# A change to a kernel

A Trainium2 kernel in Tile. Each change is traced through the code before it is run; then its result is given, and at the end why.

## The inputs

From the reference program:

~~~python
D_MODEL = 2048
BATCH = 1
SEQ = 512
DEPTH = 2
HEAD_DIM = 128
H_FOX = 6
H_DSA = 6
H_MEM = 4
D_FOX = H_FOX * HEAD_DIM
D_DSA = H_DSA * HEAD_DIM
D_MEMG = H_MEM * HEAD_DIM
D_MIX = D_FOX + D_DSA + D_MEMG
IDX_HEADS = 16
IDX_DIM = 64
INDEX_TOPK = 256
N_MEM = 256
Q_BLOCK = 128
ROPE_THETA = 10000.0
LN_EPS = 1e-5
ALPHA = (2 * DEPTH) ** 0.25
BETA = (8 * DEPTH) ** -0.25
NEG = -1e30
SPLITS = (
    D_FOX, D_FOX, D_FOX, D_FOX, H_FOX,
    D_DSA, D_DSA, D_DSA, D_DSA,
    IDX_HEADS * IDX_DIM, IDX_DIM, IDX_HEADS,
    D_MEMG, D_MEMG,
)
N_IN = sum(SPLITS)
kernel_name = "hybrid_fox_dsa_memory_deepnorm"
_drawn_inputs = setup_inputs
def setup_inputs(seed: int = 0) -> dict:
    key = jax.random.key(seed)
    ks = jax.random.split(key, 8)
    x = jax.random.normal(ks[0], (BATCH, SEQ, D_MODEL), jnp.float32)
    mem = jax.random.normal(ks[1], (BATCH, N_MEM, D_MODEL), jnp.float32)
    w_in = jax.random.normal(ks[2], (DEPTH, D_MODEL, N_IN), jnp.float32) * D_MODEL ** -0.5
    b_forget = 3.0 + 0.5 * jax.random.normal(ks[3], (DEPTH, H_FOX), jnp.float32)
    w_mem_kv = jax.random.normal(ks[4], (DEPTH, D_MODEL, 2 * D_MEMG), jnp.float32) * D_MODEL ** -0.5
    w_out = jax.random.normal(ks[5], (DEPTH, D_MIX, D_MODEL), jnp.float32) * (D_MIX ** -0.5) * BETA
    ln_gain = 1.0 + 0.05 * jax.random.normal(ks[6], (DEPTH, D_MODEL), jnp.float32)
    ln_bias = 0.02 * jax.random.normal(ks[7], (DEPTH, D_MODEL), jnp.float32)
    return {"x": x, "mem": mem, "w_in": w_in, "b_forget": b_forget, "w_mem_kv": w_mem_kv,
            "w_out": w_out, "ln_gain": ln_gain, "ln_bias": ln_bias}
def setup_inputs(seed=0):
    import zlib
    import numpy as np
    out = dict(_drawn_inputs(seed))
    spreads = {}
    factors = {'mem': 3.724, 'b_forget': 22.944, 'w_mem_kv': 3.653}
    for name, (base, spread) in spreads.items():
        noise = np.random.default_rng([zlib.crc32(name.encode()), seed]).standard_normal(out[name].shape)
        drawn = base * np.exp(spread * noise) if base else spread * noise
        out[name] = __import__('jax').numpy.asarray(drawn.astype(out[name].dtype))
    for name, factor in factors.items():
        out[name] = (out[name] * factor).astype(out[name].dtype)
    return out
~~~

## The kernel

This version passes the check below. Parts that the changes do not touch are left out, as marked.

~~~python
import math
from contextlib import ExitStack
import numpy as np
import concourse.bass as bass
import concourse.tile as tile
from concourse import mybir
from concourse._compat import with_exitstack
from concourse.masks import make_identity
F32 = mybir.dt.float32
F32R = mybir.dt.float32r
AF = mybir.ActivationFunctionType
ALU = mybir.AluOpType
AX = mybir.AxisListType
P = 128
DM = 2048
SEQ = 512
NMEM = 256
DEPTH = 2
KT = DM // P
HD = 128
H_FOX, H_DSA, H_MEM = 6, 6, 4
NH = H_FOX + H_DSA + H_MEM
IDX_HEADS, IDX_DIM = 16, 64
TOPK = 128
THETA = 10000.0
LN_EPS = 1e-5
ALPHA = (2 * DEPTH) ** 0.25
NEG = -1e30
TAKEN = -3e38
SCALE = HD ** -0.5
FQ, FK, FV, FG, FL = 0, 768, 1536, 2304, 3072
DQ, DK, DV, DG = 3078, 3846, 4614, 5382
IQ, IK, IW, MQ, MG = 6150, 7174, 7238, 7254, 7766
PACK = {0: (0, 0, 128), 1: (1, 0, 256), 2: (0, 128, 384), 3: (2, 0, 512)}
BANK_W = (512, 256, 512)
PT_PACK = {0: (0, 0), 1: (1, 0), 3: (1, 384), 2: (2, 0)}
PT_W = (512, 512, 256)
HEADS = (("f", 0), ("f", 4), ("f", 5), ("f", 1), ("d", 0), ("d", 1), ("f", 2), ("d", 2), ("d", 3),
         ("f", 3), ("d", 4), ("d", 5))
EARLY = 4
HEAD_CHUNKS = ([(c, h) for h in range(EARLY, H_FOX) for c in ("fq", "fk")]
               + [(c, h) for h in range(H_DSA) for c in ("dq", "dk")])
def head_number(key):
    return key[1] + {"f": 0, "d": H_FOX, "m": H_FOX + H_DSA}[key[0]]
OUT_GROUPS = ((12, 13, 14, 15), *(tuple(head_number(k) for k in HEADS[i:i + 4]) for i in (0, 4, 8)))
ORDER = [n for g in OUT_GROUPS for n in g]
PRODUCTS = {
    "P1": ("a", "A11", (0, 0), ((0, 0, 1), (0, 1, -1))),
    "P7": ("a", "S3", "T3", ((1, 1, -1),)),
    "Q4": ("a", "A22", "T4", ((1, 0, 1),)),
    "P2": ("b", "A12", (1, 0), ((0, 0, 1),)),
    "Q6": ("c", "S2", "T2", ((1, 0, -1),)),
    "Q5": ("c", "S1", "T1", ((1, 1, 1),)),
    "Q3": ("c", "S4", (1, 1), ((0, 1, 1),)),
}
OUT_ORDER = (("P1", 0), ("P1", 1), ("P7", 0), ("P7", 1), ("Q6", 0), ("Q6", 1), ("Q4", 0), ("Q4", 1),
             ("Q5", 0), ("Q5", 1), ("P2", 0), ("Q3", 0), ("P2", 1), ("Q3", 1))
PAIRS = 4
VALUES, GATES = 2, 5
VAL_FIRST = (("P1", 0), ("P1", 1), ("P7", 0), ("P7", 1), ("P2", 0), ("Q6", 0), ("Q6", 1), ("P2", 1),
             ("Q4", 0), ("Q4", 1))
VAL_SECOND = (("Q5", 0), ("Q5", 1), ("Q3", 0), ("Q3", 1))
VAL_CHAIN = {"P1": "d", "P7": "a", "Q6": "a", "Q4": "a", "P2": "b", "Q5": "c", "Q3": "c"}
VAL_OPENS = ("P1", "P7", "P2", "Q5")
VAL_ENDS = ("P1", "Q4", "P2", "Q3")
GROWN = {"Q6": ("P7", (0, 0)), "Q4": ("Q6", (1, 0))}
def layer_chunks(l):
    out = [("small", l, 0, None)]
    for j in range(8):
        out.append(("iq", l, j, IQ + j * P))
    for j in range(H_MEM):
        out += [("mq", l, j, MQ + j * HD), ("mg", l, j, MG + j * HD)]
    out += [("val", l, j, g) for j in range(2 * PAIRS) for g in range(4)]
    for h in range(EARLY, H_FOX):
        out += [("fq", l, h, FQ + h * HD), ("fk", l, h, FK + h * HD)]
    for h in range(H_DSA):
        out += [("dq", l, h, DQ + h * HD), ("dk", l, h, DK + h * HD)]
    for dc in range(4):
        for g in range(4):
            out.append(("out", l, dc, g))
    return out
def all_chunks():
    out = []
    for l in range(DEPTH):
        out += [("mv", l, 0, g) for g in range(4)]
        out += [("mk", l, j, j * HD) for j in range(H_MEM)]
        out += layer_chunks(l)
    return out
def stream():
    wall = all_chunks()
    where = {c: i for i, c in enumerate(wall)}
    out = []
    def product(kind, l, name, pair, gs=(0, 1)):
        right = PRODUCTS[name][2]
        for g in gs:
            if kind == "val" and name in GROWN:
                of, step = GROWN[name]
                src = ("grown", (of, where[kind, l, 2 * pair + step[1], 2 * step[0] + g]))
            elif isinstance(right, str):
                src = ("sum", (kind, l, right, pair, g))
            else:
                src = ("wall", where[kind, l, 2 * pair + right[1], 2 * right[0] + g])
            out.append(({"val": "vs"}.get(kind, kind), l, (name, pair), g, src))
    for i, c in enumerate(wall):
        kind, l, j = c[:3]
        if kind == "out":
            if c == ("out", l, 0, 0):
                for name, pair in OUT_ORDER:
                    product("out", l, name, pair)
        elif kind == "val":
            if c == ("val", l, 0, 0):
                for order in (VAL_FIRST, VAL_SECOND):
                    for pair in range(PAIRS):
                        for name, g in order:
                            product("val", l, name, pair, (g,))
        else:
            out.append((*c, ("wall", i)))
    return out
def value_columns(j):
    c = [np.arange(b, b + EARLY * HD) for b in (FQ, FK)]
    for starts in ({"f": FV, "d": DV}, {"f": FG, "d": DG}):
        c += [np.arange(HD) + starts[k] + h * HD for k, h in HEADS]
    c = np.concatenate(c)
    return c[j * 512:(j + 1) * 512]
def small_columns():
    c = np.zeros(P, np.int64)
    c[0:64] = np.arange(IK, IK + 64)
    c[64:96] = np.tile(np.arange(IW, IW + 16), 2)
    c[96:128] = np.resize(np.arange(FL, FL + H_FOX), 32)
    return c
@with_exitstack
def kernel_body(
    ctx: ExitStack,
    tc: tile.TileContext,
    wall: bass.AP,
    xt_in: bass.AP,
    x_in: bass.AP,
    memt_in: bass.AP,
    bf_in: bass.AP,
    gain: bass.AP,
    bias: bass.AP,
    gcol_in: bass.AP,
    tabs_in: bass.AP,
    out: bass.AP,
):
    nc = tc.nc
    consts = ctx.enter_context(tc.tile_pool(name="consts", bufs=1))
    raws = ctx.enter_context(tc.tile_pool(name="raws", bufs=3))
    whl = ctx.enter_context(tc.tile_pool(name="whl", bufs=4))
    slots = ctx.enter_context(tc.tile_pool(name="slots", bufs=71))
    tiny = ctx.enter_context(tc.tile_pool(name="tiny", bufs=3))
    psum = ctx.enter_context(tc.tile_pool(name="psum", bufs=8, space=bass.MemoryType.PSUM))
    dram = ctx.enter_context(tc.tile_pool(name="dram", bufs=1, space=bass.MemoryType.DRAM))
    ctx.enter_context(tc.manual_schedule())
    count = [0]
    def uid(name):
        count[0] += 1
        return f"{name}_{count[0]}"
    def slot(name, dt=F32, w=512):
        return slots.tile([P, w], dt, tag="s", name=uid(name))
    def bank(name):
        return psum.tile([P, 512], F32, tag="b", name=uid(name))
    def small(name, w, bufs=3):
        return tiny.tile([P, w], F32, tag=name, name=uid(name), bufs=bufs)
    def split(src, hi, lo):
        nc.scalar.activation(hi, src, AF.Copy)
        nc.vector.tensor_tensor(lo, src, hi.bitcast(F32), op=ALU.subtract)
    def product(ps, a, b, start, stop, more=False):
        (ah, al), (bh, bl) = a, b
        nc.tensor.matmul(ps, ah, bh, start=start, stop=False, skip_group_check=more)
        nc.tensor.matmul(ps, ah, bl, start=False, stop=False, skip_group_check=more)
        nc.tensor.matmul(ps, al, bh, start=False, stop=stop, skip_group_check=more)
    chunks = stream()
    raw, parts = {}, {}
    sums = {}
    grows = {}
    place = {c[:4]: i for i, c in enumerate(chunks)}
    for i, (kind, l, j, g, (how, key)) in enumerate(chunks):
        if how == "grown":
            grows[place[kind, l, (key[0], j[1]), g]] = i
    def load_w(i, pieces=1):
        if i < len(chunks) and chunks[i][4][0] != "grown":
            raw[i] = raws.tile([P, DM], F32, tag="raw", name=uid("raw"))
            w = DM // pieces
            kind, key = chunks[i][4]
            src = wall[key] if kind == "wall" else sums[key]
            for c in range(pieces):
                nc.sync.dma_start(raw[i][:, c * w:(c + 1) * w], src[:, c * w:(c + 1) * w])
                if i < 3 and c * 2 % pieces == 0:
                    load_mem(2 * i + c * 2 // pieces)
    def grow_w(i):
        if i in grows:
            n = grows[i]
            nc.gpsimd.dma_start(raw[n], wall[chunks[n][4][1][1]], accum_op=ALU.add,
                                max_dma_last_dim=4 * DM)
    def last_half(i):
        return i >= len(chunks) - 4
    def split_w(n, pieces=1, between=None):
        i, h = divmod(n, 2)
        if i < len(chunks):
            if last_half(i) and n < 2 * len(chunks) - 3:
                parts[n] = []
                for c in range(2):
                    hi, lo = slot("wh", F32R), slot("wl", F32R)
                    split(raw[i][:, h * 1024 + c * 512:h * 1024 + (c + 1) * 512], hi, lo)
                    parts[n].append((hi, lo))
                return
            hi = whl.tile([P, DM // 2], F32R, tag="whi", name=uid("whi"))
            lo = whl.tile([P, DM // 2], F32R, tag="wlo", name=uid("wlo"))
            w = DM // 2 // pieces
            for c in range(pieces):
                r = slice(c * w, (c + 1) * w)
                split(raw[i][:, h * 1024 + c * w:h * 1024 + (c + 1) * w], hi[:, r], lo[:, r])
                if between and c == 0:
                    between()
            parts[n] = (hi, lo)
            if last_half(i):
                parts[n] = [(hi[:, c:c + 512], lo[:, c:c + 512]) for c in (0, 512)]
            if h:
                t = raw.pop(i)
                if i in grows:
                    raw[grows[i]] = t
    mem_raw = {}
    def load_mem(j):
        mem_raw[j] = slot("memraw")
        nc.sync.dma_start(mem_raw[j], memt_in[:, j * 512:(j + 1) * 512])
    memT = {}
    def split_mem(j):
        hi, lo = slot("memh", F32R), slot("meml", F32R)
        split(mem_raw.pop(j), hi, lo)
        memT[j] = (hi, lo)
    xT = {}
    x_raw = {}
    def load_xt(k):
        x_raw[k] = slot("xraw")
        nc.sync.dma_start(x_raw[k], xt_in[:, k * 512:(k + 1) * 512])
    def split_x(k):
        hi, lo = slot("xh", F32R), slot("xl", F32R)
        split(x_raw.pop(k), hi, lo)
        xT[k] = (hi, lo)
    load_w(0, 4)
    load_w(1, 2)
    load_w(2, 2)
    load_mem(6)
    load_mem(7)
    ident = consts.tile([P, P], F32, name="ident")
    make_identity(nc, ident)
    warm = psum.tile([P, 512], F32, tag="b", name="warm")
    for n in range(18):
        nc.tensor.transpose(warm[:, (n % 4) * P:(n % 4 + 1) * P], ident, ident)
    mhalf = consts.tile([P, 1], F32, name="mhalf")
    nc.gpsimd.memset(mhalf, -0.5)
    tabs = consts.tile([P, 2, SEQ], F32, name="tabs")
    cos_d, sin_d = (tabs[:, i, :] for i in range(2))
    gcol = consts.tile([P, 2, KT], F32, name="gcol")
    bfc = consts.tile([P, DEPTH], F32, name="bfc")
    def load_tables():
        nc.sync.dma_start(bfc[96:96 + H_FOX, :], bf_in)
        nc.sync.dma_start(gcol.rearrange("p a b -> p (a b)"), gcol_in)
        nc.sync.dma_start(tabs.rearrange("p a b -> p (a b)"), tabs_in[:, :2 * SEQ])
    index_tabs = []
    def load_index_tables():
        for c in (2, 3):
            index_tabs.append(slot("tab"))
            nc.sync.dma_start(index_tabs[-1], tabs_in[:, c * SEQ:(c + 1) * SEQ])
# ... lines 266 to 269 left out
    def pool_waits():
        mark, seen = small("mark", 1), small("seen", 1)
        nc.vector.tensor_copy(mark, mhalf)
        nc.gpsimd.tensor_tensor(seen, mark, mhalf, op=ALU.mult)
    SUM_STEPS = {"T1": ((0, 0), (0, 1)), "T3": ((0, 1), (1, 1)), "T2": ("T1", (1, 1)),
                 "T4": ("T2", (1, 0))}
    def block(kind, l, pair, g, step):
        return wall[where[kind, l, 2 * pair + step[1], 2 * step[0] + g]]
    def add_weights(key, src):
        nc.gpsimd.dma_start(sums[key], src, accum_op=ALU.add, max_dma_last_dim=4 * DM)
    def weight_sums(kind, l, names, pairs):
        for name in names:
            for n, step in enumerate(SUM_STEPS[name]):
                for pair in pairs:
                    for g in range(2):
                        key = (kind, l, name, pair, g)
                        if isinstance(step, str):
                            src = sums[kind, l, step, pair, g]
                        else:
                            src = block(kind, l, pair, g, step)
                        if now[1] != "values":
# ... lines 291 to 293 left out
                        else:
                            sums[key] = dram.tile([P, DM], F32, name=uid("sum"))
                            nc.gpsimd.dma_start(sums[key], src)
                        yield
    def paced(gen, steps=2):
        n = 0
        for _ in gen:
            n += 1
            while now[1] == "kv":
                yield 1
            yield {"mem": 1, "heads": 1, "out": 3, "index": 1 + now[0]}.get(now[1], steps)
    def all_sums():
        for l in range(DEPTH):
            yield from paced(weight_sums("val", l, ("T3", "T1"), range(PAIRS)))
            while now != (l, "heads"):
                yield 1
            yield from paced(weight_sums("out", l, ("T3", "T1", "T2", "T4"), range(2)))
    crow_d = [dram.tile([H_FOX, SEQ], F32, name=f"crow{l}") for l in range(DEPTH)]
    v_d = {j: dram.tile([SEQ, 512], F32, name=f"v{j}") for j in range(2 * PAIRS)}
    x1_d = dram.tile([SEQ, DM], F32, name="x1")
    active = []
    now = (0, "index")
    before = []
    def begin(gen, wait=0, last=False, whole=False, but=None):
        active.append([wait, gen, last, whole, but])
    def tick(kind=None, half=False):
        for a in sorted(active, key=lambda a: a[2]):
            if half and a[3] or kind and a[4] == kind:
                continue
            if a[0] > 0:
                a[0] -= 1
                continue
            try:
                a[0] = (next(a[1]) or 1) - 1
            except StopIteration:
                active.remove(a)
    def run_all():
        while active:
            tick()
# ... lines 333 to 335 left out
    def gate(key, ps):
        t = slot("tanh")
        nc.scalar.activation(t, ps, AF.Tanh, scale=0.5)
        nc.vector.scalar_tensor_tensor(t, t, 1.0, ps, op0=ALU.add, op1=ALU.mult)
        gates[key] = t
    def heads_out(n, key, po):
        at = ORDER.index(n)
        kh, i, e = at // 8, at % 8 // 2, at % 2
        g = gates.pop(key)
        for t in range(2):
            if e == 0:
                ys[kh, t, i] = slot("y")
            c = slice(t * 256, (t + 1) * 256)
            nc.vector.scalar_tensor_tensor(ys[kh, t, i][:, e * 256:(e + 1) * 256], po[:, c], 0.5,
                                           g[:, c], op0=ALU.mult, op1=ALU.mult)
# ... lines 351 to 391 left out
    def rope(ps, cos, sin, pairs, rows, name):
        t1, t2 = slot(name), slot(name)
        nc.vector.tensor_tensor(t1[:rows], ps[:rows], cos[:rows], op=ALU.mult)
        for a, b, n in pairs:
            nc.vector.tensor_tensor(t2[a:a + n], ps[b:b + n], sin[b:b + n], op=ALU.mult)
        nc.vector.tensor_tensor(t1[:rows], t1[:rows], t2[:rows], op=ALU.add)
        return t1
    def index_rope(ps, rows, first, eng):
        t1, t2 = slot("rope"), slot("rope")
        cos_i, sin_i = index_tabs
        c = slice(first, SEQ)
        for a, b, n in QUARTERS[:rows // 32]:
            nc.scalar.activation(t2[a:a + n, c], ps[b:b + n, c], AF.Copy)
        nc.vector.tensor_tensor(t1[:rows, c], ps[:rows, c], cos_i[:rows, c], op=ALU.mult)
        nc.vector.tensor_tensor(t2[:rows, c], t2[:rows, c], sin_i[:rows, c], op=ALU.mult)
        eng.tensor_tensor(t1[:rows, c], t1[:rows, c], t2[:rows, c], op=ALU.subtract)
        return t1
    HALVES = ((0, 64, 64), (64, 0, 64))
    QUARTERS = ((0, 32, 32), (32, 0, 32), (64, 96, 32), (96, 64, 32))
    idx = {}
    forget = {}
    def small_work(l, sm):
# ... lines 414 to 427 left out
        yield 1
        nc.vector.tensor_scalar(d, e, 2.0, None, op0=ALU.add)
        nc.vector.reciprocal(d, d)
        nc.vector.tensor_tensor(s, e, d, op=ALU.mult)
        nc.vector.tensor_tensor(s2, s, s, op=ALU.mult)
        nc.vector.tensor_scalar(q, s2, 1.0 / 17, None, op0=ALU.mult)
        for n in (15, 13, 11, 9, 7, 5, 3):
            nc.vector.scalar_tensor_tensor(q, q, 1.0 / n, s2, op0=ALU.add, op1=ALU.mult)
            if n == 11:
                yield 1
        nc.vector.scalar_tensor_tensor(q, q, 1.0, s, op0=ALU.add, op1=ALU.mult)
        nc.vector.tensor_scalar(x, x, 0.0, None, op0=ALU.min)
        nc.vector.scalar_tensor_tensor(q, q, -2.0, x, op0=ALU.mult, op1=ALU.add)
        yield 2
        tp = bank("lft")
        for qb in range(4):
            nc.tensor.transpose(tp[:H_FOX, qb * P:(qb + 1) * P],
                                q[:, qb * H_FOX:(qb + 1) * H_FOX], ident)
        r = slice(0, H_FOX)
        ones, crow = slot("ones"), slot("crow")
        nc.gpsimd.memset(ones[r], 1.0)
        nc.vector.tensor_tensor_scan(crow[r], ones[r], tp[r], 0.0, op0=ALU.mult, op1=ALU.add)
        nc.gpsimd.dma_start(crow_d[l], crow[r])
        yield 3
        tp = bank("cqt")
        for qb in range(4):
            nc.tensor.transpose(tp[:, qb * H_FOX:(qb + 1) * H_FOX],
                                crow[r, qb * P:(qb + 1) * P], ident[r, r])
        cq = small("cq", w, bufs=2)
        nc.scalar.activation(cq, tp[:, :w], AF.Copy, scale=1 / SCALE)
        forget["cq"] = cq
    cks, biases = {}, {}
    def load_ck(l, h):
        cks[h] = slot("ck")
        nc.sync.dma_start(cks[h], bass.AP(tensor=crow_d[l].tensor, offset=crow_d[l].offset + h * SEQ,
                                          ap=[[0, P], [1, SEQ]]))
    def forget_bias(l, h):
        ck = cks.pop(h)
        bt = biases[h] = [slot("bt", w=w) for w in BANK_W]
        for qb in range(4):
            b, off, w = PACK[qb]
            c = qb * H_FOX + h
            nc.gpsimd.tensor_scalar(bt[b][:, off:off + w], ck[:, :w], -1 / SCALE,
                                    forget["cq"][:, c:c + 1], op0=ALU.mult, op1=ALU.add)
            d = bt[b][:, off + w - P:off + w]
            nc.gpsimd.affine_select(out=d, in_=d, compare_op=ALU.is_ge, fill=NEG, base=0,
                                    pattern=[[-1, P]], channel_multiplier=1)
        yield 1
    def index_scores(l):
# ... lines 477 to 479 left out
        for h in range(IDX_HEADS):
            st = idx.pop(("q", h))
            ps = [bank("ix") for _ in range(3)]
            for qb in (1, 2, 3):
# ... lines 484 to 487 left out
            for qb in (1, 2, 3):
# ... lines 489 to 493 left out
                if h == 0:
                    nc.vector.tensor_scalar(a, rel, wq, None, op0=ALU.mult)
                else:
                    nc.vector.scalar_tensor_tensor(a, rel, wq, a, op0=ALU.mult, op1=ALU.add)
            yield 1
        a0 = acc[0][:, 0:P]
        nc.gpsimd.memset(a0, 0.0)
        nc.gpsimd.affine_select(out=a0, in_=a0, compare_op=ALU.is_ge, fill=NEG, base=0,
                                pattern=[[-1, P]], channel_multiplier=1)
        for qb in (1, 2, 3):
            b, off, w = PACK[qb]
            d = acc[b][:, off + w - P:off + w]
            nc.gpsimd.affine_select(out=d, in_=d, compare_op=ALU.is_ge, fill=NEG, base=0,
                                    pattern=[[-1, P]], channel_multiplier=1)
        masks[l] = acc
    def top_keys(l):
        acc = masks[l]
        for qb in (1, 2, 3):
# ... lines 512 to 520 left out
            nc.vector.tensor_scalar(a, a, TAKEN / 2, NEG, op0=ALU.is_gt, op1=ALU.mult)
        chosen.add(l)
    def attend(l, kind, h):
        key = (kind, h)
        if kind == "f":
            bt = pr = biases.pop(h)
        q, k = qs.pop(key), ks.pop(key)
        ps = [bank("s") for _ in range(3)]
        for qb in (3, 1, 0, 2):
# ... lines 530 to 532 left out
        if kind == "d":
            assert l in chosen
            bt = masks[l]
            pr = [slot("pr", w=w) for w in BANK_W]
        nm, sums, rec = small("nm", 4), small("sums", 4), small("rec", 4)
        for qb in (3, 1, 0, 2):
            b, off, w = PACK[qb]
            c = slice(off, off + w)
            nc.vector.tensor_tensor_reduce(pr[b][:, c], ps[b][:, c], bt[b][:, c], -SCALE, -TAKEN,
                                           ALU.add, ALU.min, nm[:, qb:qb + 1])
        for qb in (3, 1, 0, 2):
            b, off, w = PACK[qb]
            nc.scalar.activation(pr[b][:, off:off + w], pr[b][:, off:off + w], AF.Exp,
                                 bias=nm[:, qb:qb + 1], scale=-1.0, accum_out=sums[:, qb:qb + 1])
        def probabilities():
            nc.vector.reciprocal(rec, sums)
            for qb in (3, 1, 0, 2):
                b, off, w = PACK[qb]
                nc.scalar.activation(pr[b][:, off:off + w], pr[b][:, off:off + w], AF.Copy,
                                     scale=rec[:, qb:qb + 1])
        before.append(probabilities)
        n = HEADS.index(key)
        load_head(("g", key), GATES + n // 4, n % 4)
        load_head(("v", key), VALUES + n // 4, n % 4)
        yield 2
        tp = [bank("pt") for _ in range(3)]
        for kt in range(4):
            tb, toff = PT_PACK[kt]
            for qb in range(kt, 4):
                b, off, w = PACK[qb]
                nc.tensor.transpose(tp[tb][:, toff + (qb - kt) * P:toff + (qb - kt + 1) * P],
                                    pr[b][:, off + kt * P:off + (kt + 1) * P], ident)
        pt = []
        for b in range(3):
            w = PT_W[b]
            if w == 512:
                hi, lo = slot("pth", F32R), slot("ptl", F32R)
            else:
                both = slot("pthl", F32R)
                hi, lo = both[:, :w], both[:, w:]
            split(tp[b][:, :w], hi, lo)
            pt.append((hi, lo))
        yield 1
        gate(key, turned(("g", key), "gt"))
        v = slot("vh", F32R), slot("vl", F32R)
        split(vraw.pop(("v", key)), *v)
        yield 1
        po = bank("po")
# ... lines 581 to 586 left out
    def operand(name, i, y):
        left[name, i] = slot("yh", F32R), slot("yl", F32R)
        split(y, *left[name, i])
    def early_operands():
        for i in range(4):
            operand("A11", i, ys[0, 0, i])
            if i % 2:
                yield 1
        yield 1
        for i in range(4):
            operand("S3", i, ys[0, 1, i])
            yield 2
    def first_difference(i):
        a, b = ys[0, 0, i], ys[0, 1, i]
        nc.vector.tensor_tensor(b, a, b, op=ALU.subtract)
    def late_operands():
        for i in range(4):
            t = ys.pop((0, 1, i))
            nc.vector.tensor_tensor(t, t, ys[1, 1, i], op=ALU.add)
            ys["S2", i] = t
            yield 1
            operand("S2", i, t)
            yield 1
        for i in range(4):
            operand("A22", i, ys.pop((1, 1, i)))
            yield 1
        for i in range(4):
            t = ys.pop((0, 0, i))
            nc.vector.tensor_tensor(t, t, ys["S2", i], op=ALU.subtract)
            operand("S1", i, t)
            yield 1
        for i in range(4):
            operand("A12", i, ys[1, 0, i])
            t = ys.pop((1, 0, i))
            nc.vector.tensor_tensor(t, t, ys.pop(("S2", i)), op=ALU.subtract)
            yield 1
            operand("S4", i, t)
            yield 1
    vx, vleft, vraw = {}, {}, {}
    def x_block(t, kh, i, e, part):
        return xT[8 * kh + 2 * i + e][part].bitcast(F32)[:, t * 256:(t + 1) * 256]
    def val_sum(name, i, terms, into=None):
        sums = {t: vx.get((t, i), into) for t, _, _ in terms if isinstance(t, str)}
        dst = vx[name, i] = into or slot("vx")
        for e in range(2):
            d = dst[:, e * 256:(e + 1) * 256]
            halves = [sums[t][:, e * 256:(e + 1) * 256] if isinstance(t, str)
                      else x_block(*t, i, e, h) for t, h, _ in terms]
            acc, signs = halves[0], [op for _, _, op in terms]
            for x, op in zip(halves[1:], signs[1:]):
                nc.vector.tensor_tensor(d, acc, x, op=op)
                acc = d
    def val_hi(name, i):
        hi, lo = vleft[name, i] = slot("vxh", F32R), slot("vxl", F32R)
        nc.scalar.activation(hi, vx[name, i], AF.Copy)
    def val_lo(name, i):
        hi, lo = vleft[name, i]
        nc.vector.tensor_tensor(lo, vx.pop((name, i)), hi.bitcast(F32), op=ALU.subtract)
    def val_operands():
        add, sub = ALU.add, ALU.subtract
        a11, a12, a21, a22 = (0, 0), (0, 1), (1, 0), (1, 1)
        for i in range(4):
            val_sum("S3", i, ((a11, 0, add), (a21, 0, sub), (a11, 1, add), (a21, 1, sub)))
            yield 1
        for i in range(4):
            val_hi("S3", i)
            val_sum("S2", i, (("S3", 0, add), (a22, 0, add), (a22, 1, add)))
            yield 1
            val_lo("S3", i)
            yield 1
        for i in range(4):
            hi, lo = vleft["S2", i] = slot("vxh", F32R), slot("vxl", F32R)
            nc.scalar.activation(hi, vx["S2", i], AF.Copy, scale=-1.0)
            yield 1
            nc.vector.scalar_tensor_tensor(lo, vx["S2", i], -1.0, hi.bitcast(F32),
                                           op0=ALU.mult, op1=ALU.subtract)
        yield from wait_for("P7")
        making.append("S1")
        for n in range(9):
            if n < 4:
                val_sum("S1", n, ((a11, 0, add), ("S2", 0, sub), (a11, 1, add)))
            elif n < 8:
                val_sum("S4", n - 4, ((a12, 0, add), ("S2", 0, sub), (a12, 1, add)),
                        vx.pop(("S2", n - 4)))
            yield 1
            if n == 4:
                yield from wait_for("Q6")
            if n:
                name, i = (("S1", n - 1), ("S4", n - 5))[n > 4]
                val_lo(name, i)
            if n < 8:
                val_hi(*(("S1", n), ("S4", n - 4))[n > 3])
# ... lines 679 to 681 left out
    def wait_for(name):
        while name not in val_done:
            yield 1
    def val_left(name, i, e, st):
        if name in ("A11", "A12", "A22"):
            t, kh = int(name[1]) - 1, int(name[2]) - 1
            c = t * 256 + st * P
            return tuple(a[:, c:c + P] for a in xT[8 * kh + 2 * i + e])
        c = e * 256 + st * P
        return tuple(a[:, c:c + P] for a in vleft[name, i])
    def val_out(name, pair, ps):
        if pair == PAIRS - 1:
            val_done.append(name)
            for k in [k for k in vleft if k[0] == PRODUCTS[name][1]]:
                del vleft[k]
        j = 2 * pair
        for st in range(2):
            m1, m7 = ("M1", pair, st), ("M7", pair, st)
            if name in ("P1", "P7"):
                d = vraw[m1 if name == "P1" else m7] = slot("vraw")
                nc.scalar.activation(d, ps[st], AF.Copy)
            elif name == "P2":
                d = slot("vraw")
                nc.vector.tensor_tensor(d, ps[st], vraw[m1], op=ALU.add)
                begin(store_v(d, (j, st)), 1)
            elif name == "Q6":
                d, e = slot("vraw"), vraw.pop(m7)
                nc.vector.scalar_tensor_tensor(d, ps[st], -1.0, vraw[m1], op0=ALU.mult,
                                               op1=ALU.subtract)
                nc.vector.tensor_tensor(e, e, d, op=ALU.add)
                begin(store_v(d, (j + 1, 2 + st)), 1)
                begin(store_v(e, (j + 1, st)), 1)
            elif name == "Q4":
                d = vraw.pop(m1)
                nc.vector.tensor_tensor(d, d, ps[st], op=ALU.add)
                begin(store_v(d, (j, 2 + st)), 1)
            else:
                d = slot("vraw")
                nc.scalar.activation(d, ps[st], AF.Copy)
                begin(store_v(d, (j + 1, st + 2 * (name == "Q5")), True), 1)
    stored = {}
    def store_v(t, key, add=False):
        stored[key] = stored.get(key, 0) + 1
        j, st = key
        to = v_d[j][st * P:(st + 1) * P, :]
        if add:
            nc.gpsimd.dma_start(to, t, accum_op=ALU.add)
        else:
            nc.gpsimd.dma_start(to, t)
        yield 1
    def load_head(key, j, c):
        assert all(stored[j, st] == 1 + j % 2 for st in range(4))
        t = vraw[key] = slot("vraw")
        nc.sync.dma_start(t.rearrange("p (s c) -> p s c", s=4),
                          v_d[j].rearrange("(s p) c -> p s c", s=4)[:, :, c * HD:(c + 1) * HD])
    def turned(key, name):
        t = vraw.pop(key)
        tp = bank(name)
        for st in range(4):
            nc.tensor.transpose(tp[:, st * P:(st + 1) * P], t[:, st * P:(st + 1) * P], ident)
        return tp
    def load_qk(h):
        for j in range(2):
            load_head(("qk"[j], h), j, h)
    def qk_head(h):
        for name, to in (("q", qs), ("k", ks)):
            tp = turned((name, h), "qk")
            hi, lo = slot("qh", F32R), slot("ql", F32R)
            split(tp, hi, lo)
            to["f", h] = (hi, lo)
            yield 1
    z, stats = {}, {}
    def load_res(l, st, dc):
        z[st, dc] = slot("z")
        src = x_in if l == 0 else x1_d
        nc.gpsimd.dma_start(z[st, dc], src[st * P:(st + 1) * P, dc * 512:(dc + 1) * 512])
    def norm_stats(st):
        mv, rs = small("mv", 2, bufs=4), small("rs", 1, bufs=4)
        nc.vector.bn_aggr(mv, stats.pop(st).rearrange("p (a b) -> p a b", a=8))
        nc.vector.tensor_scalar(rs, mv[:, 1:2], LN_EPS, None, op0=ALU.add)
        nc.gpsimd.tensor_tensor(rs, rs, mhalf, op=ALU.pow)
        return mv, rs
    rows = {}
    def load_row(l, c, eng):
        for name, src in (("g", gain), ("b", bias)):
            t = rows[name, c] = slot("row")
            eng.dma_start(t, bass.AP(tensor=src.tensor, offset=src.offset + l * DM + c * 512,
                                     ap=[[0, P], [1, 512]]))
    def load_rows(l):
        for c in range(4):
            load_row(l, c, nc.gpsimd)
    def normalise(st, c, mv, rs):
        nc.vector.tensor_scalar(z[st, c], z[st, c], mv[:, 0:1], rs, op0=ALU.subtract, op1=ALU.mult)
    def next_x():
        ms = [norm_stats(st) for st in range(4)]
        for c in range(4):
            for st in range(4):
                normalise(st, c, *ms[st])
            yield 1
        for k in range(KT):
            c, o = divmod(k, 4)
            tp = bank("xt")
            for st in range(4):
                nc.tensor.transpose(tp[:, st * P:(st + 1) * P], z[st, c][:, o * P:(o + 1) * P], ident)
            xf, hi, lo = slot("xf"), slot("xh", F32R), slot("xl", F32R)
            nc.scalar.activation(xf, tp, AF.Identity, bias=gcol[:, 1, k:k + 1],
                                 scale=gcol[:, 0, k:k + 1])
            nc.scalar.activation(hi, xf, AF.Copy)
            eng = nc.gpsimd if k % 2 else nc.vector
            eng.tensor_tensor(lo, xf, hi.bitcast(F32), op=ALU.subtract)
            xT[k] = (hi, lo)
            if k % 2:
                yield 1
        for c in range(4):
            for st in range(4):
                nc.gpsimd.dma_start(x1_d[st * P:(st + 1) * P, c * 512:(c + 1) * 512], z.pop((st, c)))
                if st % 2:
                    yield 1
    def residual_rows(l):
        tiles = [(st, c) for c in range(4) for st in range(4)]
        t = {}
        for n in range(len(tiles) + 1):
            if n:
                st, c = tiles[n - 1]
                d = t.pop(n - 1)
                nc.vector.tensor_tensor(d, d, rows["g", c], op=ALU.mult)
                nc.vector.tensor_tensor(d, d, rows["b", c], op=ALU.add)
                nc.gpsimd.dma_start(x1_d[st * P:(st + 1) * P, c * 512:(c + 1) * 512], d)
                if st == 3:
                    del rows["g", c], rows["b", c]
            if n < len(tiles):
                st, c = tiles[n]
                if st == 0:
                    load_row(l - 1, c, nc.sync)
                t[n] = slot("z")
                nc.sync.dma_start(t[n], x1_d[st * P:(st + 1) * P, c * 512:(c + 1) * 512])
            yield 2
    terms = {}
    def residual(st, dc, ps, sign=1, c=slice(0, 512), last=False):
        t = z[st, dc][:, c]
        op = ALU.add if sign > 0 else ALU.subtract
        if (st, dc) not in terms:
            terms[st, dc] = True
            nc.vector.scalar_tensor_tensor(t, t, ALPHA, ps, op0=ALU.mult, op1=op)
        else:
            nc.vector.tensor_tensor(t, t, ps, op=op)
        if last:
            if st not in stats:
                stats[st] = small("stats", 8 * 6, bufs=4)
            for e in range(c.start // 256, c.stop // 256):
                o = 6 * (2 * dc + e)
                nc.vector.bn_stats(stats[st][:, o:o + 6], z[st, dc][:, e * 256:(e + 1) * 256])
    def bias_rows(st):
        nc.gpsimd.dma_start(out[st * P:(st + 1) * P, :],
                            bass.AP(tensor=bias.tensor, offset=bias.offset + (DEPTH - 1) * DM,
                                    ap=[[0, P], [1, DM]]))
    def finish(st):
        mv, rs = norm_stats(st)
        nmr = small("nmr", 1)
        nc.vector.tensor_scalar(nmr, mv[:, 0:1], rs, -1.0, op0=ALU.mult, op1=ALU.mult)
        for c in range(4):
            yield 1
            t = z.pop((st, c))
            nc.scalar.activation(t, t, AF.Identity, bias=nmr, scale=rs)
            nc.vector.tensor_tensor(t, t, rows["g", c], op=ALU.mult)
            nc.gpsimd.dma_start(out[st * P:(st + 1) * P, c * 512:(c + 1) * 512], t,
                                accum_op=ALU.add)
    def finish_at_once(st):
        mv, rs = norm_stats(st)
        t = [z.pop((st, c)) for c in range(4)]
        for n in range(6):
            if n < 4:
                nc.vector.scalar_tensor_tensor(t[n], t[n], mv[:, 0:1], rows["g", n],
                                               op0=ALU.subtract, op1=ALU.mult)
            if n > 1:
                c = n - 2
                nc.vector.scalar_tensor_tensor(t[c], t[c], rs, rows["b", c], op0=ALU.mult,
                                               op1=ALU.add)
                nc.sync.dma_start(out[st * P:(st + 1) * P, c * 512:(c + 1) * 512], t[c])
    out_ps, chains, kept = {}, {}, []
    RES_LOADS = {0: [(st, dc) for dc in (0, 1) for st in (0, 1)],
                 1: [(st, dc) for dc in (2, 3) for st in (0, 1)], 2: [(2, 1), (3, 1)],
                 3: [(2, 3), (3, 3)], 4: [(2, 0), (3, 0)], 5: [(2, 2), (3, 2)]}
    def rows_product(ps, st, some, start, stop, more=False, c=slice(0, 512)):
        for k, (y, e, w) in enumerate(some):
            r = slice(e * 256 + st * P, e * 256 + (st + 1) * P)
            product(ps[:, c], tuple(a[:, r] for a in y), tuple(a[:, c] for a in w),
                    start and k == 0, stop and k == len(some) - 1, more)
    def weight_cols(n, kk):
        return tuple(a[:, kk * P:(kk + 1) * P] for a in parts[n])
    first = {l: min(i for i, c in enumerate(chunks) if c[1] == l) for l in range(DEPTH)}
    for i, (kind, l, j, col, _) in enumerate(chunks):
        late = last_half(i)
        if kind == "out":
            step = OUT_ORDER.index(j)
            name, pair = j
            chain, aname, _, targets = PRODUCTS[name]
            opens = name in ("P1", "P2", "Q6")
            if col == 0:
                if opens:
# ... lines 882 to 892 left out
                if opens:
                    chains[VAL_CHAIN[name], pair] = [bank("v"), bank("v")]
            zs = chains[VAL_CHAIN[name], pair]
        elif kind == "mv":
            if col == 0:
                out_ps = {m: bank("v") for m in range(2)}
        else:
            ps = bank("c")
        for h in range(2):
            n = 2 * i + h
            if h == 0 and i > 0:
                grow_w(i)
                load_w(i + 2)
                if 2 <= i < 6:
                    for k in range(4 * i - 8, 4 * i - 4):
                        load_xt(k)
                elif i == 7:
                    load_tables()
            if n < 6:
                split_mem(n + 2)
            split_w(n + 3)
            for k in range(2 * n - 20, 2 * n - 18) if n < 16 else range(12, 16) if n == 16 else ():
                if k >= 0:
                    split_x(k)
            if kind == "out" and late:
                for e, w in enumerate(parts[n]):
                    kept.append((left[aname, 2 * col + h], e, w))
                    rows_product(zs[0], 0, kept[-1:], len(kept) == 1, h == col == e == 1, not opens)
                if h == col == 1:
                    residual(0, (2, 3)[name == "Q3"], zs[0], last=True)
                if len(kept) == 16:
                    finish_at_once(0)
                    rows_product(chains["b", 1][1], 1, kept[:8], True, True)
                    residual(1, 2, chains["b", 1][1], last=True)
                    for c in (0, 256):
                        ps = bank("z")
                        c = slice(c, c + 256)
                        rows_product(ps, 1, kept[8:], True, True, c=c)
                        residual(1, 3, ps[:, c], 1, c, True)
                    finish_at_once(1)
            elif kind == "out":
                for st in range(2):
                    for e in range(2):
                        r = slice(e * 256 + st * P, e * 256 + (st + 1) * P)
                        product(zs[st], tuple(a[:, r] for a in left[aname, 2 * col + h]),
                                tuple(a[:, e * 512:(e + 1) * 512] for a in parts[n]),
                                opens and col == h == e == 0,
                                col == h == e == 1, not opens)
            elif kind == "vs":
                for st in range(2):
                    for e in range(2):
                        product(zs[st], val_left(aname, 2 * col + h, e, st),
                                tuple(a[:, e * 512:(e + 1) * 512] for a in parts[n]),
                                opens and col == h == e == 0, col == h == e == 1, not opens)
            elif kind == "mv":
                for m in range(2):
# ... lines 949 to 954 left out
            elif kind == "mk":
                for kk in range(8):
# ... lines 957 to 959 left out
                    product(ps[:, :256], weight_cols(n, kk), tuple(a[:, c:c + 256] for a in m),
                            k == 0, k == KT - 1)
            else:
                cols = slice(P if kind == "iq" else 0, SEQ)
                for kk in range(8):
                    k = 8 * h + kk
                    product(ps[:, cols], weight_cols(n, kk), tuple(a[:, cols] for a in xT[k]),
                            k == 0, k == KT - 1)
            del parts[n]
            if h == 0:
                while before:
                    before.pop(0)()
                tick(kind, kind in ("out", "vs"))
        while before:
            before.pop(0)()
        if kind == "mk":
            t = slot("kmem", F32R)
            split(ps[:, :256], t[:, 0:256], t[:, 256:512])
            kmem[l, j] = t
            if j == 3:
                load_index_tables()
        elif kind == "mv" and col == 3:
            vmem[l] = []
            for m in range(2):
# ... lines 984 to 986 left out
        elif kind in ("mq", "fq", "fk"):
            hi, lo = slot("qh", F32R), slot("ql", F32R)
            split(ps, hi, lo)
            (ks if kind == "fk" else qs)[kind[0], j] = (hi, lo)
        elif kind in ("dq", "dk"):
            t = rope(ps, cos_d, sin_d, HALVES, P, "rope")
            hi, lo = slot("qh", F32R), slot("ql", F32R)
            split(t, hi, lo)
            (ks if kind == "dk" else qs)["d", j] = (hi, lo)
        elif kind == "mg":
            gate(("m", j), ps)
        elif kind == "vs":
            if col == 1:
                val_out(name, pair, zs)
                if name in VAL_ENDS:
                    del chains[VAL_CHAIN[name], pair], zs
        elif kind == "small":
            sm = slot("sm")
            nc.scalar.activation(sm, ps, AF.Copy)
            r = slice(96, 96 + H_FOX)
            nc.scalar.activation(sm[r], ps[r], AF.Identity, bias=bfc[r, l:l + 1])
            t = index_rope(ps, 64, 0, nc.vector)
# ... lines 1009 to 1017 left out
        elif kind == "iq":
            t = index_rope(ps, P, P, nc.gpsimd)
            for e in range(2):
                s = slot("iqs", F32R)
                r, o = (slice(0, 64), slice(64, 128)) if e == 0 else (slice(64, 128), slice(0, 64))
                c = slice(P, SEQ)
                nc.scalar.activation(s[r, c], t[r, c], AF.Copy)
                nc.vector.tensor_tensor(s[o, c], t[r, c], s.bitcast(F32)[r, c], op=ALU.subtract)
# ... lines 1026 to 1032 left out
        if kind in ("fk", "dk"):
            begin(attend(l, kind[0], j), 1 + ((kind, j) in (("dk", 0), ("dk", 2), ("dk", 4))), whole=True)
        if kind == "mv" and l > 0:
            now = (l, "kv")
        if kind == "small":
# ... lines 1038 to 1112 left out
    def one(half):
        inv = (THETA ** (-np.arange(half, dtype=np.float64) / half)).astype(np.float32)
        ang = (np.arange(SEQ, dtype=np.float32)[None, :] * inv[:, None]).astype(np.float32)
        ang = ang.astype(np.float64)
        return np.cos(ang).astype(np.float32), np.sin(ang).astype(np.float32)
# ... lines 1118 to 1124 left out
def kernel(x, mem, w_in, b_forget, w_mem_kv, w_out, ln_gain, ln_bias):
# ... lines 1126 to 1132 left out
    for i, (kind, l, j, col) in enumerate(chunks):
# ... lines 1134 to 1162 left out
    args = [nc.dram_tensor(f"in_{n}_dram", a.shape, mybir.dt.from_np(a.dtype), kind="ExternalInput").ap()
            for n, a in arrays.items()]
    args.append(nc.dram_tensor("out_0_dram", (SEQ, DM), F32, kind="ExternalOutput").ap())
# ... lines 1166 to 1170 left out
~~~

## The check

Each version is built for the chip and then run in the instruction-level simulator with its race detector on. The run must end, and the outputs must be finite and agree with the reference within bounds. A version can fail by a data race, a semaphore race, a deadlock, NaN or inf, wrong values, a read of memory that it has not written, or a refusal by the build. The simulator fills memory that was never written with NaN and refuses most reads of bytes that still belong to an earlier tile. Tile gives a tile its slot at its first write; tiles of one tag take their slots in the order in which the code first writes them, while other ready work may be reordered; a deadlock over slots is found when the kernel is built. The race detector takes semaphore waits and drains, with what follows from them, as order. Queue order serves between TensorE's matmuls and transposes, except in the row-tile case below; on another engine it does not order a compute instruction's write after an earlier compute instruction's read, whatever the distance. It also counts as data races, when nothing orders them, two engines on one PSUM bank and 32-partition quadrant, reads included; two matmuls from different row tiles of one tiling mode into one bank and quadrant; and two Pool instructions in which different Q7 cores both read or both write the same 16 partitions, the cores being counted from each operand's start partition. A wait on an engine's compute instruction covers its earlier compute instructions. Most reads of SBUF or PSUM bytes last written under another tensor's name are refused, padding included.

## Change 1, to the kernel above

~~~diff
--- before.py
+++ after.py
@@ -64,6 +64,7 @@
 VAL_OPENS = ("P1", "P7", "P2", "Q5")
 VAL_ENDS = ("P1", "Q4", "P2", "Q3")
 GROWN = {"Q6": ("P7", (0, 0)), "Q4": ("Q6", (1, 0))}
+ADD_STEPS = 5
 def layer_chunks(l):
     out = [("small", l, 0, None)]
     for j in range(8):
@@ -173,11 +174,14 @@
     chunks = stream()
     raw, parts = {}, {}
     sums = {}
-    grows = {}
+    grows, lends, kept_raw = {}, {}, {}
     place = {c[:4]: i for i, c in enumerate(chunks)}
     for i, (kind, l, j, g, (how, key)) in enumerate(chunks):
         if how == "grown":
             grows[place[kind, l, (key[0], j[1]), g]] = i
+            if j[0] == "Q4":
+                lends[place[kind, l, ("P2", j[1]), g]] = i
+    lent = {i: n for n, i in lends.items()}
     def load_w(i, pieces=1):
         if i < len(chunks) and chunks[i][4][0] != "grown":
             raw[i] = raws.tile([P, DM], F32, tag="raw", name=uid("raw"))
@@ -189,10 +193,17 @@
                 if i < 3 and c * 2 % pieces == 0:
                     load_mem(2 * i + c * 2 // pieces)
     def grow_w(i):
-        if i in grows:
+        if i in grows and grows[i] not in lent:
             n = grows[i]
             nc.gpsimd.dma_start(raw[n], wall[chunks[n][4][1][1]], accum_op=ALU.add,
                                 max_dma_last_dim=4 * DM)
+    def add_w(n):
+        i, h = divmod(n + ADD_STEPS, 2)
+        if i in lent:
+            r = slice(h * 1024, (h + 1) * 1024)
+            nc.vector.tensor_tensor(raw[i][:, r], raw[i][:, r], kept_raw[lent[i]][:, r], op=ALU.add)
+            if h:
+                del kept_raw[lent[i]]
     def last_half(i):
         return i >= len(chunks) - 4
     def split_w(n, pieces=1, between=None):
@@ -220,6 +231,8 @@
                 t = raw.pop(i)
                 if i in grows:
                     raw[grows[i]] = t
+                if i in lends:
+                    kept_raw[i] = t
     mem_raw = {}
     def load_mem(j):
         mem_raw[j] = slot("memraw")
@@ -911,6 +924,7 @@
             if n < 6:
                 split_mem(n + 2)
             split_w(n + 3)
+            add_w(n)
             for k in range(2 * n - 20, 2 * n - 18) if n < 16 else range(12, 16) if n == 16 else ():
                 if k >= 0:
                     split_x(k)
~~~

### Trace

1. The diff, hunk by hunk.
 - `ADD_STEPS = 5`: a new constant, used only as `n + ADD_STEPS`.
 - `lends`, `kept_raw`, `lent`: host dictionaries. `lends` maps chunk `("P2", pair), g` to chunk `("Q4", pair), g`, and `lent` is the inverse.
 - `grow_w`: the accumulating DMA into `raw[n]` is skipped when `n` is a Q4 chunk.
 - `add_w`: a new VectorE add, `raw[i][:, r] += kept_raw[lent[i]][:, r]`, on `[128, 1024]` fp32 halves of tag `raw`.
 - `split_w`: after the second half of a P2 chunk, `kept_raw[i] = t` keeps its `raw` tile.
 - Main loop: `add_w(n)` comes directly after `split_w(n + 3)`. The pool line `tc.tile_pool(name="raws", bufs=3)` is unchanged.

2. Are the right bytes added? `GROWN["Q4"]` is `("Q6", (1, 0))`, so its wall block was `where[kind, l, 2 * pair + 0, 2 + g]`. P2's right operand is `(1, 0)`, giving `where[kind, l, 2 * pair + 0, 2 + g]`. The block and `g` are the same. The operand values match, since P2's raw tile is only read by `split`.

3. Are the keys present? In `stream()` value chunks carry kind `"vs"` and `j = (name, pair)`. `place` is keyed by `c[:4]`, so `place["vs", l, ("P2", pair), g]` exists. `VAL_FIRST` contains both P2 halves, and both come before the matching Q4 halves. No KeyError arises from the map.

4. Positions inside one pair, from `VAL_FIRST`: P1g0=0, P1g1=1, P7g0=2, P7g1=3, P2g0=4, Q6g0=5, Q6g1=6, P2g1=7, Q4g0=8, Q4g1=9. At chunk p, h=0: `grow_w(p)`, `load_w(p + 2)`, `split_w` of chunk p+1 second half, `add_w` of chunk p+2 second half. At h=1: `split_w` of chunk p+2 first half, `add_w` of chunk p+3 first half (n = 2p+1, n+5 = 2(p+3)).

5. Does each add come after its sources and before its readers?
 - Q4g0 (8): `raw[8]` is set when Q6g0's second half is split, at p=4 h=0. `kept_raw[4]` is set at p=3 h=0. The adds are at p=5 h=1 and p=6 h=0. The splits of chunk 8 are at p=6 h=1 and p=7 h=0, each after its add.
 - Q4g1 (9): `raw[9]` is set at p=5 h=0, `kept_raw[7]` at p=6 h=0. The adds are at p=6 h=1 and p=7 h=0, the splits at p=7 h=1 and p=8 h=0.
 In code order the dataflow is right, and Tile tracks these accesses by tile, so it places the waits: the removed DMA's wait is replaced by a tracked VectorE dependency.

6. Legality of the add: two SBUF fp32 inputs, both starting at partition 0, with an fp32 output over the first input at identical addresses. There is no PSUM operand and no cross-quadrant pair. The output equals the input elementwise, and `tensor_tensor` has no two-port mode in which one half would run ahead. It is legal.

7. Lifetimes of tag `raw`, three slots. Tiles first written, by `load_w`: P7g0 at p=0, P7g1 at p=1, P2g0 at p=2, P2g1 at p=5, the next P1g0 at p=8. Chunks 5, 6, 8 and 9 are "grown" and reuse P7's tiles.
 - P7g0's tile: used by chunks 2, 5 and 8; last read at p=7 h=0.
 - P7g1's tile: used by chunks 3, 6 and 9; last read at p=8 h=0.
 - P2g0's tile: formerly last read at p=3 h=0 by `split_w`; now last read by the add at p=6 h=0.
 - P2g1's tile: formerly last read at p=6 h=0; now p=7 h=0.

8. Count at each load. At p=0 h=0: P1g1 and P7g0, two. At p=1: P7g0 and P7g1, two (P1g1 ended at p=0). At p=2: plus P2g0, three. At p=5 h=0, `load_w(7)` writes P2g1: before the change P2g0 had ended at p=3, so three tiles; now P7g0, P7g1, P2g0 and P2g1 are all needed, four against `bufs=3`. At p=8: P7g0, P2g0 and P2g1 are over, so there is room. The only excess is at p=5, in the first pair of layer 0 already.

9. Can P2g1's load simply wait? The earliest slot to come free is P2g0's, whose last reader is the add of Q4g0's second half on VectorE at p=6 h=0. The VectorE order as written from the load is: at p=5 h=1, `split_w` of chunk 7 first half, with `nc.vector.tensor_tensor(lo, src, hi.bitcast(F32), ...)` reading P2g1's tile; then the add of 8's first half; at p=6 h=0, the split of chunk 7 second half, again reading P2g1; then the add that frees P2g0. The load waits for the add, the add stands behind the split on a strict FIFO engine, and the split waits for the load. That is a closed cycle. The P7 tiles come free later still, at p=7 and p=8, after splits of chunks 8 and 9 that need these adds.

10. Could another order open the cycle? The two adds of Q4g0 do not depend on P2g1's data, so a scheduler free to lift them above both P2g1 splits would free the slot. The body, however, enters `tc.manual_schedule()`, which points to instructions kept in the order written, with pacing done by hand in `tick` and `begin`. What that mode does is the remaining doubt.

11. Other places. A fourth `raw` slot is absent: the pool still has 3 × 8 KiB per partition. For Q6, `grow_w` still runs its DMA, because Q6 chunks are not in `lent`. The `out` chunks never have `how == "grown"`, so they are untouched. Lines left out in `val_out` and `weight_sums` do not create `raw` tiles in what is printed, and nothing rests on them.

12. Weighing: values, keys, operand rules and ordering of the adds hold. The slot count does not: P2g0 is held across P2g1's first write, with its release behind readers of P2g1 on the same engine. A deadlock over the slots of `raw`, found at the build, is the forecast; a pass remains only if the adds are hoisted.

Verdict before the run: it deadlocks (chance of passing: 13 in 100).

### Result

The version deadlocked.

~~~text
DeadlockException: Deadlock detected!
Tile raw_597_2880 (needed by I-2881, InstDMACopy from kernel.py::192) is waiting for a slot of tag 'raw' of pool 'raws' (bufs=3); all of that tag's slots are held by raw_551_2651, raw_558_2694, raw_577_2761.
If the tiles on a line above must be live at the same time, raise bufs= for their tag or give some of them another tag.
  line 1180, in kernel: with tile.TileContext(nc) as tc:
~~~

## Trying a fix

Steps 8 and 9 found this: by their count the waiting `raw_597_2880` is P2g1, and the three holders are P7g0, P7g1 and P2g0 against `bufs=3`. `ADD_STEPS = 5` releases P2g0 too late; Q4g0 needs both adds before `load_w` writes P2g1, while Q4g1 can keep 5.

~~~diff
--- before.py
+++ after.py
@@ -65,5 +65,5 @@
 VAL_ENDS = ("P1", "Q4", "P2", "Q3")
 GROWN = {"Q6": ("P7", (0, 0)), "Q4": ("Q6", (1, 0))}
-ADD_STEPS = 5
+ADD_STEPS = (8, 5)
 def layer_chunks(l):
     out = [("small", l, 0, None)]
@@ -199,10 +199,12 @@
                                 max_dma_last_dim=4 * DM)
     def add_w(n):
-        i, h = divmod(n + ADD_STEPS, 2)
-        if i in lent:
-            r = slice(h * 1024, (h + 1) * 1024)
-            nc.vector.tensor_tensor(raw[i][:, r], raw[i][:, r], kept_raw[lent[i]][:, r], op=ALU.add)
-            if h:
-                del kept_raw[lent[i]]
+        for g, steps in enumerate(ADD_STEPS):
+            i, h = divmod(n + steps, 2)
+            if i in lent and chunks[i][3] == g:
+                r = slice(h * 1024, (h + 1) * 1024)
+                nc.vector.tensor_tensor(raw[i][:, r], raw[i][:, r], kept_raw[lent[i]][:, r],
+                                        op=ALU.add)
+                if h:
+                    del kept_raw[lent[i]]
     def last_half(i):
         return i >= len(chunks) - 4
~~~

Q4g0's adds move to p=4, h=0 and h=1, directly after `split_w` puts Q6g0's tile in `raw[8]`; P2g0 is then over before the load at p=5. P2g1 is kept until p=7, before the next load at p=8, so three slots suffice. Q4g1 cannot use 8, since `kept_raw[7]` appears only at p=6. Pools do not grow. The remaining risk is a fault elsewhere that the failed build hid. Chance of passing: 88 in 100.

The patched version passed the check.

The run confirms that the build ends and the values agree once both Q4g0 adds stand before the write of P2g1; the patched version was not run on a chip. The patch cures the fault, and all VectorE adds of the change stay. The run does not show that both adds need to stand before that write, as the try says: what closes the cycle is an add written behind a split of P2g1, the first of which is at p=5, h=1, and an order with the second add between the load and that split was not run. In the patched version the load of P2g1 may start only after Q4g0's second add at p=4, h=1, where the kernel before the change needed P2g0's splits to end at p=3.

## Why change 1 failed

When all slots of its tag are held, a new tile waits until one is released, as the message shows; here, under `tc.manual_schedule()`, the wait can end only if the releasing read does not itself stand behind work that needs the new tile. Before change 1, P2g0 was last read by its second split at p=3, h=0, so its slot was free when P2g1 was first written at p=5, and three slots sufficed.

On a chip. The build stops while the instructions are being ordered, so no program exists and nothing reaches a chip.

The trace in hindsight. Step 8 decided it by counting four tiles at p=5 against `bufs=3`, and step 9 by following the wait through VectorE. Both hold on a recount. Step 11 is wrong in one detail: it speaks of lines left out in `val_out`, which is printed whole. Step 10's doubt about `tc.manual_schedule()` is settled for this case: the build did not hoist the adds to open the cycle, and once the patched version wrote Q4g0's adds earlier, it passed. That the stop fell in the first pair of layer 0 is likely, as the message prints only tile numbers. The trace named no second fault, and the run of the patched version showed none.

To carry over. When a change keeps a pooled tile for a later reader, recount the live tiles of its tag at every later first write against `bufs`, and check whether the read that frees the slot is written behind work needing the waiting load.
